# A change to a kernel

A Trainium2 kernel in raw Bass. Each change is traced through the code before it is run; then its result is given, and at the end why.

## The inputs

From the reference program:

~~~python
D_MODEL = 1024
BATCH = 1
SEQ = 1024
DEPTH = 2
GRID_W = 64
CTX_LEN = 256
N_MIXERS = 4
EPS = 1e-6
ROPE_THETA = 10000.0
BLOCK = 128
N_FOURIER_GROUPS = 4
FOURIER_GROUP = D_MODEL // N_FOURIER_GROUPS
CONV_WIDTH = 3
MLA_HEADS = 16
MLA_Q_RANK = 256
MLA_KV_RANK = 128
MLA_NOPE = 128
MLA_ROPE = 64
MLA_V = 128
MLA_SCALE = (MLA_NOPE + MLA_ROPE) ** -0.5
GQA_Q_HEADS = 16
GQA_KV_HEADS = 4
GQA_GROUP = GQA_Q_HEADS // GQA_KV_HEADS
GQA_HEAD_DIM = 64
GQA_SCALE = GQA_HEAD_DIM ** -0.5
WINDOW = 128
N_EXPERTS = 16
N_EXPERT_GROUPS = 4
EXPERTS_PER_GROUP = N_EXPERTS // N_EXPERT_GROUPS
TOP_K = 2
EXPERT_FF = 256
N_FOURIER_LAYERS = (DEPTH + 3) // N_MIXERS
N_CONV_LAYERS = (DEPTH + 2) // N_MIXERS
N_MLA_LAYERS = (DEPTH + 1) // N_MIXERS
N_GQA_LAYERS = DEPTH // N_MIXERS
kernel_name = "hybrid_interleaved_diffusion_backbone"
~~~

The reference program's inputs, by name, type and shape:

~~~text
x: float32 [1, 1024, 1024]
c: float32 [1, 1024]
ctx: float32 [1, 256, 1024]
c_ctx: float32 [1024]
w_ada: float32 [2, 1024, 6144]
b_ada: float32 [2, 6144]
norm_mix: float32 [2, 1024]
norm_ffn: float32 [2, 1024]
fourier_w_out: float32 [1, 1024, 1024]
conv_w_in: float32 [1, 1024, 3072]
conv_w: float32 [1, 3, 1024]
conv_w_out: float32 [1, 1024, 1024]
mla_w_in: float32 [0, 1024, 448]
mla_q_norm: float32 [0, 256]
mla_kv_norm: float32 [0, 128]
mla_w_uq: float32 [0, 256, 3072]
mla_w_ukv: float32 [0, 128, 4096]
mla_q_gain: float32 [0, 192]
mla_k_gain: float32 [0, 192]
mla_w_out: float32 [0, 2048, 1024]
gqa_w_in: float32 [0, 1024, 1536]
gqa_q_gain: float32 [0, 64]
gqa_k_gain: float32 [0, 64]
gqa_sink: float32 [0, 16]
gqa_w_out: float32 [0, 1024, 1024]
router_w: float32 [1024, 16]
router_bias: float32 [16]
moe_w_gate: float32 [2, 16, 1024, 256]
moe_w_up: float32 [2, 16, 1024, 256]
moe_w_down: float32 [2, 16, 256, 1024]
~~~

## The kernel

This version passes the check below. Parts that the changes do not touch are left out, as marked.

~~~python
import numpy as np
from contextlib import ExitStack
import concourse.bass as bass
from concourse import mybir
P = 128
SEQ, D = 1024, 1024
NT = SEQ // P
NC = D // P
BANK = 512
GROUPS, GROUP = 4, 256
EXPERTS, EGROUPS, PER_GROUP, TOP = 16, 4, 4, 2
FF = 256
PAIRS = SEQ * TOP
MAX_SLOTS = (PAIRS + EXPERTS * (P - 1)) // P
ADA = 6 * D
ADA_BLOCK = 256
N_ADA = ADA // ADA_BLOCK
EPS = 1e-6
TILES = [(1, 2), (257, 2), (513, 2), (769, 2), (2, 4), (514, 4), (4, 8), (0, 8)]
N_FOLD = 384
# ... lines 21 to 35 left out
C_IDENT, C_ONES, C_LOWER, C_ROW = 0, 128, 256, 384
# ... lines 37 to 52 left out
def backbone(nc, x, c, w_ada, b_ada, norm_mix, norm_ffn, fourier_w_out, conv_w_in, conv_w, conv_w_out,
# ... lines 54 to 58 left out
    def sem(name):
        return top.enter_context(nc.semaphore(name))
    def width(shape):
        n = 4
        for k in shape[1:]:
            n *= k
        return n
    class Region:
        def __init__(self, start):
            self.at = start
        def put(self, name, shape, dt=f32):
            t = nc.alloc_sbuf_tensor_at(name, shape, dt, offset=self.at)
            self.at += (width(shape) + 31) // 32 * 32
            return t
# ... lines 73 to 76 left out
    X = keep.put("X", [P, NT, D])
    XS = [keep.put(f"XS{i}", [P, D]) for i in range(2)]
    ROWS = keep.put("ROWS", [P, 4, D])
    G1, GS2, SH2, G2 = (ROWS[:, i, :] for i in range(4))
    K = keep.put("K", [P, N_CONST])
    ident, ones, lower = (K[:, a:a + P] for a in (C_IDENT, C_ONES, C_LOWER))
    RW = keep.put("RW", [P, NC, EXPERTS])
# ... lines 84 to 86 left out
    SC = keep.put("SC", [P, NC])
    NM = keep.put("NM", [P, 2, NC])
    AC = keep.put("AC", [P, 3, NC])
    SHS = keep.put("SHS", [P, 2, GROUPS])
    SS, VAR, SD, RS, RT = (keep.put(n, [P, NT]) for n in ("SS", "VAR", "SD", "RS", "RT"))
    TOKI = keep.put("TOKI", [P, MAX_SLOTS], u32)
    WOF = keep.put("WOF", [P, MAX_SLOTS])
# ... lines 94 to 96 left out
    ada_at = keep.at
    ACC = keep.put("ACC", [P, ADA])
    WA = [keep.put(f"WA{i}", [P, NC, ADA_BLOCK]) for i in range(2)]
    fourier_at = keep.at
    NF = keep.put("NF", [P, D])
    phase = keep.at
    PT = Region(base).put("PT", [P, NC, 2, N_FREQ])
    r = Region(base + width(PT.shape))
    FAB = r.put("FAB", [P, 2, D])
    FAA = r.put("FAA", [P, 2, D])
    r = Region(fourier_at)
    XN = r.put("XN", [P, NT, D])
    fold_at = r.at
    FB = r.put("FB", [P, 4, D])
    fa_at = r.at
    FA = r.put("FA", [P, 4, D])
    TB = r.put("TB", [P, N_TABLE])
    ef_at = r.at
    EF = [r.put(f"EF{i}", [P, 2, 2, N_FREQ]) for i in range(2)]
    assert r.at <= base + width(arena.shape) - 32, (r.at - base, width(arena.shape))
    r = Region(fa_at)
    FAAB = r.put("FAAB", [P, D])
    FAAA = r.put("FAAA", [P, D])
    WAE = Region(ef_at).put("WAE", [P, 2, NC, ADA_BLOCK])
    FT = Region(fourier_at).put("FT", [P, NC, SEQ])
    WF = Region(fold_at).put("WF", [P, NC, D])
    VS = Region(ada_at - width(SQ.shape)).put("VS", [P, 2, N_FOLD])
    r = Region(phase)
    WGU = [r.put(f"WGU{i}", [P, NC, 2 * FF]) for i in range(2)]
    WD = [r.put(f"WD{i}", [P, FF // P, D]) for i in range(2)]
    slots_at = r.at
    XG = [r.put(f"XG{i}", [P, D]) for i in range(2)]
    XT = [r.put(f"XT{i}", [P, NC, P]) for i in range(2)]
    YO = [r.put(f"YO{i}", [P, D]) for i in range(2)]
# ... lines 131 to 146 stand in the diff
    ZT = r.put("ZT", [P, NC, SEQ])
    WIN = [r.put(f"WIN{i}", [P, NC, 3, P]) for i in range(2)]
    CB = [r.put(f"CB{i}", [P, BANK]) for i in range(2)]
    U = r.put("U", [P, SEQ + 2])
    Z = Region(base + width(X.shape)).put("Z", [P, SEQ])
    assert r.at <= base + width(arena.shape) - 32, (r.at - base, width(arena.shape))
    BB = Region(base + width(X.shape) + width(Z.shape)).put("BB", [P, SEQ])
    XN2 = Region(zt_at).put("XN2", [P, NT, D])
    WOUT = Region(phase).put("WOUT", [P, NC, D])
    PS = top.enter_context(nc.psum_tensor("PS", [P, 8, BANK], f32))
    def bank(i, n=1):
        return PS[:, i:i + n, :].rearrange("p b n -> p (b n)")
    h_dram = [nc.dram_tensor(f"h_dram{i}", [SEQ, D], f32, kind="Internal").ap() for i in range(2)]
    y_dram = [nc.dram_tensor(f"y_dram{i}", [MAX_SLOTS * P, D], f32, kind="Internal").ap() for i in range(2)]
    consts_in, small_in, c_in, tables_in = sem("consts_in"), sem("small_in"), sem("c_in"), sem("tables_in")
    bias_in, norm_row_in, out_done = (
        sem(n) for n in ("bias_in", "norm_row_in", "out_done"))
    wf_in = [sem(f"wf_in{i}") for i in range(GROUPS)]
    wout_in = [sem(f"wout_in{i}") for i in range(4)]
    x_in = [sem(f"x_in{i}") for i in range(4)]
    res_in = [sem(f"res_in{i}") for i in range(NT)]
    wa_in = [sem(f"wa_in{i}") for i in range(4)]
    win_in = [sem(f"win_in{i}") for i in range(2)]
    h_stored = [sem(f"h_stored{i}") for i in range(4)]
    gathered = [[sem(f"gathered{layer}_{i}") for i in range(2)] for layer in range(2)]
# ... lines 172 to 178 stand in the diff
     gu_mm, silu_g, he_ready, he_tr, heT_ready, yd_mm, yo_ready, added, xn2_ready, conv_tr, hT_act,
     hT_dve, cin_mm, cb_ready, bb_ready, u_ready, z_ready, u_zero) = (
        sem(n) for n in ("pt_scaled rs_ready scaled acc_clear wa_used silu_c sq_done var_ready sd_ready folds cols_mm cols_ready step1_mm "
                         "pt_act pt_dve ef_ready step2_mm vs_ready ft_act ft_dve rows_mm row_evac y_mm x_ready "
                         "h_ready h_tr hT_ready router_mm logits_sig mask_ready rank_mm hot_ready table_mm routed "
                         "xt_tr xt_act xt_dve gu_mm silu_g he_ready he_tr heT_ready yd_mm yo_ready added "
                         "xn2_ready conv_tr hT_act hT_dve cin_mm cb_ready bb_ready u_ready z_ready u_zero").split())
# ... lines 186 to 191 stand in the diff
    WA_ALL = [WA[0][:], WA[1][:], WAE[:, 0], WAE[:, 1]]
    ALWAYS = PAIRS // P // 2
    SLOTS_OF = [(MAX_SLOTS + 1) // 2, MAX_SLOTS // 2]
    def ada_columns(layer, b):
# ... lines 196 to 201 left out
    def _(sp):
        sp.dma_start(K[:], constants).then_inc(consts_in, 16)
        xv = x_rows.rearrange("(t p) d -> p t d", p=P)
        for q in range(4):
            sp.dma_start(XN[:, q, :], xv[:, q, :]).then_inc(x_in[q], 16)
            sp.dma_start(XN[:, q + 4, :], xv[:, q + 4, :]).then_inc(x_in[q], 16)
        sp.dma_start(TB[:], tables).then_inc(tables_in, 16)
        for b in range(ADA_MIXER):
            if b >= 4:
                sp.wait_ge(wa_used, b - 3)
            load_ada(sp, 0, b, b % 4)
        for par in range(2):
            sp.wait_ge(wa_used, ADA_MIXER - 3 + par)
            load_ada(sp, 0, ADA_MIXER + par, par)
        with sp.Fori(ADA_MIXER // 2 + 1, N_ADA // 2) as i:
            for par in range(2):
                sp.wait_ge(wa_used, 2 * i + par - 1)
# ... lines 219 to 221 left out
        def load_gate_up(layer, e, par):
            for j, w in enumerate((moe_w_gate, moe_w_up)):
                src = w[layer].rearrange("e d f -> (e d) f")[ds(e * D, D), :].rearrange("(c p) f -> p c f", p=P)
                sp.dma_start(WGU[par][:, :, j * FF:(j + 1) * FF], src).then_inc(wgu_in[par], 16)
        def load_down(layer, e, par):
            src = moe_w_down[layer].rearrange("e f d -> (e f) d")[ds(e * FF, FF), :].rearrange("(f p) d -> p f d", p=P)
            sp.dma_start(WD[par][:], src).then_inc(wd_in[par], 16)
        def store_y(layer, s, par):
            sp.dma_start(y_dram[layer][ds(s * P, P), :], YO[par][:]).then_inc(y_stored[par], 16)
        def slot(layer, s, par, first=False, load2=True, load1=True):
# ... lines 232 to 244 left out
        for layer in range(2):
            for m in range(NT):
                sp.wait_ge(h_ready, layer * NT + m + 1)
                sp.dma_start(h_dram[layer][m * P:(m + 1) * P, :], H[m % 4][:]).then_inc(h_stored[m % 4], 16)
            sp.wait_ge(routed, layer + 1)
# ... lines 250 to 257 left out
            def skip_pair(i):
                sp.wait_ge(yo_ready, 2 * i + layer * MAX_SLOTS)
                for par in range(2):
# ... lines 261 to 265 left out
                    sp.wait_ge(y_stored[par], i * 16 + n * 16)
# ... lines 267 to 272 left out
            if layer == 0:
                with sp.Fori(0, ADA_MIXER // 2) as i:
                    for k in range(2):
                        slot(layer, 2 * i + (1 + k), 1 - k)
                        sp.wait_ge(wa_used, 2 * i + (N_ADA + k - 1))
# ... lines 278 to 286 left out
            with sp.Else():
                sp.wait_ge(wd_in[0], (PAIR_LOOPS + 1 + layer * SLOTS_OF[0]) * 16)
                sp.sem_inc(wd_in[0], 16)
                sp.wait_ge(yo_ready, 2 * PAIR_LOOPS + layer * MAX_SLOTS)
                for s in range(2 * PAIR_LOOPS, MAX_SLOTS):
                    sp.wait_ge(y_stored[s % 2], (s // 2 + layer * SLOTS_OF[s % 2]) * 16)
                    store_y(layer, s, s % 2)
            if layer == 0:
                def load_win(j, par):
                    src = conv_w_in[0].rearrange("(c p) (s n) -> p c s n", p=P, s=3)
                    for s in range(3):
                        sp.dma_start(WIN[par][:, :, s, :], src[:, :, s, ds(j * P, P)]).then_inc(win_in[par], 16)
                def load_ada_pair(j):
                    for k in range(2):
# ... lines 301 to 307 stand in the diff
                    for k in range(2):
                        sp.wait_ge(cin_mm, 4 * i + (2 * k - 2))
                        load_win(2 * i + k, k)
                        load_ada_pair(2 * i + (k - 1))
                load_ada_pair(NC - 1)
                sp.wait_ge(cin_mm, 2 * NC)
                for q in range(4):
                    sp.dma_start(WOUT[:, 2 * q:2 * q + 2, :],
                                 conv_w_out[0, 2 * q * P:2 * (q + 1) * P, :].rearrange("(j p) n -> p j n", p=P)
                                 ).then_inc(wout_in[q], 16)
        for m, (first, step) in enumerate(TILES):
            sp.wait_ge(added, 2 * NT + 2 * (m + 1))
            sp.dma_start(out_rows[ds(first, P, step=step), :], X[:, m, :]).then_inc(out_done, 16)
        sp.wait_ge(out_done, 16 * NT)
    @block.gpsimd
    def _(pool):
# ... lines 324 to 335 left out
        for layer in range(2):
# ... lines 337 to 341 left out
            pool.wait_ge(routed, layer + 1)
# ... lines 343 to 351 left out
                with pool.If(used > 2 * i):
                    for s in slots:
                        slot(layer, s, s % 2)
            for par in range(2):
# ... lines 356 to 366 stand in the diff
        def link(ins):
            count[0] += 1
            ins.then_inc(act_step, 1)
            act.wait_ge(act_step, count[0])
        with nc.allow_non_contiguous_dma(reason="vectors by channel, a few KB"):
            act.dma_start(CC[:], c[0].rearrange("(p k) -> p k", k=NC)).then_inc(c_in, 16)
            for i in range(2):
                act.dma_start(NM[:, i, :], norm_mix[i].rearrange("(k p) -> p k", p=P)).then_inc(small_in, 16)
            act.dma_start(RW[:], router_w.rearrange("(k p) e -> p k e", p=P)).then_inc(small_in, 16)
            act.dma_start(RB[:], router_bias.partition_broadcast(P)).then_inc(small_in, 16)
            for t in range(3):
# ... lines 378 to 395 stand in the diff
        def pt_evac(dt):
            act.wait_ge(step1_mm, dt + 1)
            nc.scalar.activation(PT[:, dt, :, 0:256], bank(dt % 2).rearrange("p (s n) -> p s n", s=2),
                                 ACT.Copy).then_inc(pt_act, 1)
# ... lines 400 to 427 left out
        for ch in range(4, NC):
            mix_evac(ch)
        act.wait_ge(ef_ready, GROUPS)
        for m, (first, step) in enumerate(TILES):
            act.dma_start(X[:, m, :], x_rows[ds(first, P, step=step), :]).then_inc(res_in[m], 16)
        def row_evac_act(n, row, b):
            act.wait_ge(rows_mm, n)
# ... lines 435 to 459 stand in the diff
                nc.scalar.activation(XT[par][:, 0:4, :].rearrange("p c n -> p (c n)"), bank(0),
                                     ACT.Copy).then_inc(xt_act, 1)
            def slot(s, par, more=True):
                b = layer * MAX_SLOTS
# ... lines 464 to 478 left out
            act.wait_ge(routed, layer + 1)
            used = slots_used(act)
            done = layer * MAX_SLOTS + 2
            with act.Fori(ALWAYS, PAIR_LOOPS) as i:
# ... lines 483 to 485 left out
                with act.Else():
                    act.wait_ge(xt_act, 2 * i + done)
# ... lines 488 to 490 left out
                slot(MAX_SLOTS - 2, 1)
                slot(MAX_SLOTS - 1, 0, more=False)
            with act.Else():
                act.wait_ge(xt_act, 2 * PAIR_LOOPS + done)
# ... lines 495 to 504 stand in the diff
                                         scale=AC[:, 1, ch:ch + 1], bias=AC[:, 0, ch:ch + 1]).then_inc(hT_act, 1)
                def cin_evac(q, half, first=False):
                    b = 3 * half
                    act.wait_ge(cin_mm, q + 1)
                    if not first:
                        act.wait_ge(u_ready, q - 1)
                    nc.scalar.activation(CB[half][:], bank(b), ACT.Copy).then_inc(cb_ready, 1)
                    if not first:
                        act.wait_ge(z_ready, j_of(q, half))
                    nc.scalar.activation(BB[:, half * BANK:(half + 1) * BANK], bank(b + 2),
# ... lines 515 to 524 left out
                row_evac_act(5, G1, 6)
                row_evac_act(6, SH2, 4)
                act.wait_ge(row_evac, 7)
                row_evac_act(8, G2, 4)
    @block.vector
    def _(dve):
        V = nc.vector
        count = [0]
        def link(ins):
# ... lines 534 to 550 stand in the diff
        V.tensor_tensor(FB[:], XN[:, 0:4, :], XN[:, 4:8, :], ALU.subtract).then_inc(folds, 1)
        link(V.tensor_tensor(FA[:], XN[:, 0:4, :], XN[:, 4:8, :], ALU.add))
        V.tensor_tensor(FAB[:], FA[:, 0:2, :], FA[:, 2:4, :], ALU.subtract).then_inc(folds, 1)
        link(V.tensor_tensor(FAA[:], FA[:, 0:2, :], FA[:, 2:4, :], ALU.add))
        dve.wait_ge(folds, 2)
        V.tensor_tensor(FAAB[:], FAA[:, 0, :], FAA[:, 1, :], ALU.subtract).then_inc(folds, 1)
        V.tensor_tensor(FAAA[:], FAA[:, 0, :], FAA[:, 1, :], ALU.add).then_inc(folds, 1)
        def ada_block(dst, par, loads, step_at):
            dve.wait_ge(wa_in[par], loads * 16)
            for k in range(NC):
                ins = V.scalar_tensor_tensor(out=dst, in0=WA_ALL[par][:, k, :], scalar=SC[:, k:k + 1], in1=dst,
                                             op0=ALU.mult, op1=ALU.add)
                if k < NC - 1:
                    ins.then_inc(dve_step, 1)
                    dve.wait_ge(dve_step, step_at + (k + 1))
            ins.then_inc(wa_used, 1)
        def ada_first(b):
            ada_block(ACC[:, b * ADA_BLOCK:(b + 1) * ADA_BLOCK], b % 2, (b - ADA_MIXER) // 2 + 1 + ADA_EARLY, count[0])
            count[0] += NC - 1
# ... lines 570 to 582 left out
        link(V.scalar_tensor_tensor(out=AC[:, 1, :], in0=bank(6)[:, NC:2 * NC], scalar=1.0, in1=NM[:, 0, :],
                                    op0=ALU.add, op1=ALU.mult))
# ... lines 585 to 589 left out
        V.tensor_scalar(SHS[:], SHS[:], at_zero, None, ALU.mult).then_inc(cols_ready, 1)
        dve.wait_ge(cols_ready, 1)
        def ef(g):
# ... lines 593 to 596 left out
            for i in range(2):
                ins = V.scalar_tensor_tensor(out=EF[g % 2][:, i], in0=b, scalar=AC[:, 1 + i, 2 * g + 1:2 * g + 2],
# ... lines 599 to 601 left out
            V.tensor_tensor(zero, zero, SHS[:, :, g], ALU.add).then_inc(ef_ready, 1)
        def mix_evac(ch):
# ... lines 604 to 609 left out
            V.tensor_tensor(FT[:, ch, 767:639:-1], u[:, 256:384], v[:, 256:384], ALU.add).then_inc(ft_dve, 1)
# ... lines 611 to 616 left out
        for ch in range(4, NC):
            mix_evac(ch)
        for b in range(4):
            ada_first(ADA_MIXER + b)
        def residual(n, m, b):
            dve.wait_ge(y_mm, n + 1)
            if n >= 2:
# ... lines 624 to 636 stand in the diff
            V.scalar_tensor_tensor(out=GS2, in0=bank(b, 2), scalar=1.0, in1=NF[:], op0=ALU.add,
# ... lines 638 to 655 stand in the diff
                return a.rearrange("p m (g e) -> p (m g) e", g=EGROUPS)
            def tiny(i, n):
                return TINY[:, i, 0:n]
            def over_e(a, n):
# ... lines 660 to 664 left out
            first, second, m1, m2 = t3(5), t3(6), t3(7), t3(8)
            link(V.tensor_tensor(biased, scores, RB[:, None, :].to_broadcast([P, NT, EXPERTS]), ALU.add))
            def first_of(dst, src, best, n, prio_b, shape):
                link(V.tensor_tensor(eq_of(n), src, best, ALU.is_equal))
# ... lines 669 to 688 left out
            link(V.tensor_tensor(g4(m1), g4(first), over_e(in_group, MG), ALU.mult))
            link(V.tensor_tensor(g4(m2), g4(second), over_e(in_group, MG), ALU.mult))
            both = t3(9)
            V.tensor_tensor(both, m1, m2, ALU.add).then_inc(mask_ready, 1)
            for i, mk in enumerate((m1, m2)):
                link(V.tensor_tensor(t3(10 + i), mk, scores, ALU.mult))
                link(V.tensor_reduce(tiny(8 + i, NT), t3(10 + i), X_AXIS, ALU.add))
            link(V.tensor_tensor(tiny(10, NT), tiny(8, NT), tiny(9, NT), ALU.add))
            link(V.reciprocal(tiny(11, NT), tiny(10, NT)))
            for i in range(TOP):
# ... lines 699 to 706 stand in the diff
            counts = tiny(12, EXPERTS)
            link(V.tensor_tensor(counts, before[:, NT - 1, :], total[:, NT - 1, :], ALU.add))
            over = t3(15).rearrange("p m e -> p (m e)").rearrange("p (e j) -> p e j", j=NT)
            link(V.tensor_tensor(over, counts[:, :, None].to_broadcast([P, EXPERTS, NT]),
                                 K[:, None, C_STEP:C_STEP + NT].to_broadcast([P, EXPERTS, NT]), ALU.is_gt))
            n_slots, start, end = tiny(13, EXPERTS), tiny(14, EXPERTS), tiny(15, EXPERTS)
            link(V.tensor_reduce(n_slots, over, X_AXIS, ALU.add))
            lower_e = SMALL[:, 16:18].rearrange("p a m e -> p (a m e)").rearrange("p (e k) -> p e k", k=EXPERTS)
            link(V.tensor_tensor(lower_e, n_slots[:, None, :].to_broadcast([P, EXPERTS, EXPERTS]),
                                 K[:, C_TRI:C_TRI + EXPERTS ** 2].rearrange("p (e k) -> p e k", k=EXPERTS), ALU.mult))
            link(V.tensor_reduce(start, lower_e, X_AXIS, ALU.add))
            link(V.tensor_tensor(end, start, n_slots, ALU.add))
            ended = SMALL[:, 18:23].rearrange("p a m e -> p (a m e)")[:, 0:MAX_SLOTS * EXPERTS].rearrange(
# ... lines 720 to 741 left out
            A = TOP * NT
            V.tensor_tensor(ROWHOT[:], row_f[:, :, None].to_broadcast([P, A, P]),
                            K[:, None, C_ROW:C_ROW + P].to_broadcast([P, A, P]), ALU.is_equal).then_inc(hot_ready, 1)
            link(V.tensor_tensor(SLOTHOT[:, :, 1, :], slot_f[:, :, None].to_broadcast([P, A, MAX_SLOTS]),
                                 K[:, None, C_SLOT:C_SLOT + MAX_SLOTS].to_broadcast([P, A, MAX_SLOTS]), ALU.is_equal))
            for i in range(TOP):
                V.tensor_tensor(SLOTHOT[:, i * NT:(i + 1) * NT, 0, :], SLOTHOT[:, i * NT:(i + 1) * NT, 1, :],
                                K[:, C_TOKEN:C_TOKEN + NT][:, :, None].to_broadcast([P, NT, MAX_SLOTS]),
                                ALU.mult).then_inc(hot_ready, 1)
            dve.wait_ge(hot_ready, 5 * layer + 3)
            for i in range(TOP):
                V.tensor_tensor(SLOTHOT[:, i * NT:(i + 1) * NT, 1, :], SLOTHOT[:, i * NT:(i + 1) * NT, 1, :],
# ... lines 754 to 761 stand in the diff
                V.tensor_copy(HET[par][:].rearrange("p f n -> p (f n)"), bank(3)[:, 0:FF]).then_inc(heT_ready, 1)
            def gated(s, par):
                dve.wait_ge(silu_g, s + (b + 1))
                V.tensor_tensor(HE[par][:], SG[:], bank(2)[:, FF:2 * FF], ALU.mult).then_inc(he_ready, 1)
# ... lines 766 to 768 left out
            def y_evac(s, par, stored, never_stored=False):
                dve.wait_ge(yd_mm, s + (b + 1))
                if not never_stored:
                    dve.wait_ge(y_stored[par], stored * 16 + layer * SLOTS_OF[par] * 16)
                V.scalar_tensor_tensor(out=YO[par][:], in0=bank(4, 2), scalar=WOF[:, ds(s, 1)], in1=G2,
                                       op0=ALU.mult, op1=ALU.mult).then_inc(yo_ready, 1)
# ... lines 775 to 828 left out
                dve.sem_inc(yo_ready, 3)
            if layer == 0:
                dve.wait_ge(cols_mm, 2)
                link(V.tensor_copy(AC[:, 0, :], bank(6)[:, 0:NC]))
# ... lines 833 to 848 stand in the diff
                    for at, (a, n, tok, step) in enumerate(((0, 2 * P, 2, 4), (2 * P, P, 4, 8), (3 * P, P, 0, 8))):
                        ins = V.tensor_scalar(HT[:, ch, tok:SEQ:step], src[:, a:a + n], AC[:, 1, ch:ch + 1],
                                              AC[:, 0, ch:ch + 1], ALU.mult, ALU.add)
                    ins.then_inc(hT_dve, 1)
# ... lines 853 to 856 left out
                with dve.Fori(0, NC) as j:
                    for half in range(2):
                        dve.wait_ge(cb_ready, 2 * j + (half + 1))
                        V.tensor_tensor(U[:, 1 + half * BANK:1 + (half + 1) * BANK], CB[half][:],
                                        bank(3 * half + 1), ALU.mult).then_inc(u_ready, 1)
                    dve.wait_ge(u_ready, 2 * j + 2)
                    at = j * per_block + count[0]
                    V.tensor_scalar(Z[:], U[:, 1:SEQ + 1], CW[:, 1, ds(j, 1)], None, ALU.mult).then_inc(dve_step, 1)
                    dve.wait_ge(dve_step, at + 1)
                    V.scalar_tensor_tensor(out=Z[:], in0=U[:, 0:SEQ], scalar=CW[:, 0, ds(j, 1)], in1=Z[:],
                                           op0=ALU.mult, op1=ALU.add).then_inc(dve_step, 1)
                    dve.wait_ge(dve_step, at + 2)
                    V.scalar_tensor_tensor(out=Z[:], in0=U[:, 2:SEQ + 2], scalar=CW[:, 2, ds(j, 1)], in1=Z[:],
                                           op0=ALU.mult, op1=ALU.add).then_inc(dve_step, 1)
                    dve.wait_ge(dve_step, at + 3)
                    dve.wait_ge(bb_ready, 2 * j + 2)
                    V.tensor_tensor(ZT[:, ds(j, 1), :].rearrange("p a n -> p (a n)"), Z[:], BB[:],
                                    ALU.mult).then_inc(z_ready, 1)
                    dve.wait_ge(z_ready, j + 1)
                    for k in range(2):
                        ada_block(ACC[:, ds((2 * j + (ADA_MIXER + k)) * ADA_BLOCK, ADA_BLOCK)], k,
                                  j + (ADA_LOADS + ADA_MIXER // 2 + 1), j * per_block + (3 + k * (NC - 1) + count[0]))
# ... lines 879 to 886 stand in the diff
        def columns():
            for j in range(2 * NC):
                ins = T.matmul(bank(6)[:, j:j + 1], ACC[:, j * P:(j + 1) * P], ones[:, 0:1], start=True, stop=True)
            ins.then_inc(cols_mm, 1)
        def row(piece, b):
            for h in range(2):
                ins = T.matmul(bank(b + h), ones, ACC[:, piece * D + h * BANK:piece * D + (h + 1) * BANK],
                               start=True, stop=True)
            ins.then_inc(rows_mm, 1)
        def step1(dt):
            if dt >= 2:
                pe.wait_ge(pt_act, 2 * dt - 3)
            cs = slice(dt * P, (dt + 1) * P)
# ... lines 900 to 912 left out
            T.matmul(bank(3)[:, 0:256], FAAA[:, cs], TB[:, 2816:3072], start=True, stop=True).then_inc(step1_mm, 1)
        def step2(g):
            pe.wait_ge(ef_ready, g + 1)
            for r in range(2):
# ... lines 917 to 924 left out
                for i in range(2):
                    at = N_FOLD + i * P
                    T.matmul(bank(b + i)[:, N_FOLD:BANK], cos, e[:, 0, at:at + P], start=True, stop=False)
                    T.matmul(bank(b + i)[:, N_FOLD:BANK], msin, e[:, 1, at:at + P], start=False, stop=True)
                T.matmul(bank(b + 1)[:, 0:N_FOLD], sin, e[:, 1, 0:N_FOLD], start=True, stop=True).then_inc(step2_mm, 1)
# ... lines 930 to 932 left out
            step1(dt)
        pe.wait_ge(wa_used, ADA_MIXER)
        columns()
        for g in range(GROUPS):
# ... lines 937 to 943 stand in the diff
            for ch in range(NC):
                if m == 0 and ch % 2 == 0:
                    pe.wait_ge(wf_in[ch // 2], 16)
                for h in range(2):
                    ins = T.matmul(bank(b + h), FT[:, ch, m * P:(m + 1) * P], WF[:, ch, h * BANK:(h + 1) * BANK],
                                   start=ch == 0, stop=ch == NC - 1)
            ins.then_inc(y_mm, 1)
# ... lines 951 to 991 stand in the diff
                pe.wait_ge(gathered[layer][par], nth * 16)
                for ch in range(NC):
                    ins = T.transpose(bank(0, 2)[:, ch * P:(ch + 1) * P], XG[par][:, ch * P:(ch + 1) * P], ident)
                ins.then_inc(xt_tr, 1)
            def gate_up(s, par, nth):
                pe.wait_ge(xt_act, s + (b0 + 1))
                pe.wait_ge(xt_dve, s + (b0 + 1))
                pe.wait_ge(wgu_in[par], nth * 32 + layer * SLOTS_OF[par] * 32)
                for ch in range(NC):
                    ins = T.matmul(bank(2), XT[par][:, ch, :], WGU[par][:, ch, :], start=ch == 0, stop=ch == NC - 1)
                ins.then_inc(gu_mm, 1)
            def hidden_transposes(s, par):
                for f in range(FF // P):
                    ins = T.transpose(bank(3)[:, f * P:(f + 1) * P], HE[par][:, f * P:(f + 1) * P], ident)
                ins.then_inc(he_tr, 1)
            def down(s, par, nth):
                pe.wait_ge(heT_ready, s + (b0 + 1))
                pe.wait_ge(wd_in[par], nth * 16 + layer * SLOTS_OF[par] * 16)
                for h in range(2):
                    for f in range(FF // P):
                        ins = T.matmul(bank(4 + h), HET[par][:, f, :], WD[par][:, f, h * BANK:(h + 1) * BANK],
                                       start=f == 0, stop=f == FF // P - 1)
                ins.then_inc(yd_mm, 1)
# ... lines 1015 to 1023 left out
            pe.wait_ge(routed, layer + 1)
# ... lines 1025 to 1056 left out
            if layer == 0:
                pe.wait_ge(wa_used, N_ADA + ADA_MIXER)
                columns()
                pe.wait_ge(xn2_ready, NT)
                for ch in range(NC):
# ... lines 1062 to 1064 left out
                    for m in range(NT):
                        ins = T.transpose(bank(2 * (ch % 2), 2)[:, m * P:(m + 1) * P],
                                          XN2[:, m, ch * P:(ch + 1) * P], ident)
                    ins.then_inc(conv_tr, 1)
                pe.wait_ge(hT_act, NC)
                pe.wait_ge(hT_dve, NC)
                def cin(j_plus, par, half, wait_free):
# ... lines 1072 to 1074 left out
                    for slot_b, s in enumerate((1, 2, 0)):
                        for ch in range(NC):
                            ins = T.matmul(bank(3 * half + slot_b), WIN[par][:, ch, s, :],
                                           HT[:, ch, half * BANK:(half + 1) * BANK], start=ch == 0, stop=ch == NC - 1)
                    ins.then_inc(cin_mm, 1)
# ... lines 1080 to 1088 left out
                pe.wait_ge(wa_used, 2 * N_ADA)
                row(2, 6)
                pe.wait_ge(bb_ready, 2 * NC)
                row(3, 4)
                pe.wait_ge(row_evac, 5)
                row(4, 6)
# ... lines 1095 to 1112 stand in the diff
def kernel(**inputs):
    import numpy as _np
    import concourse.bacc as _bacc
    from concourse import mybir as _mybir
# ... lines 1117 to 1120 left out
    for name, value in given:
        a = _np.ascontiguousarray(value)
        arrays[f"in_{name}_dram"] = a
        args.append(nc.dram_tensor(f"in_{name}_dram", a.shape, _mybir.dt.from_np(a.dtype), kind="ExternalInput").ap())
# ... lines 1125 to 1128 left out
~~~

## The check

Each version is built for the chip and then run in the instruction-level simulator with its race detector on. The run must end, and the outputs must be finite and agree with the reference within bounds. A version can fail by a data race, a semaphore race, a deadlock, NaN or inf, wrong values, a read of memory that it has not written, or a refusal by the build. The simulator fills memory that was never written with NaN and refuses most reads of bytes that still belong to an earlier tile. The race detector takes semaphore waits and drains, with what follows from them, as order. Queue order serves between TensorE's matmuls and transposes, except in the row-tile case below; on another engine it does not order a compute instruction's write after an earlier compute instruction's read, whatever the distance. It also counts as data races, when nothing orders them, two engines on one PSUM bank and 32-partition quadrant, reads included; two matmuls from different row tiles of one tiling mode into one bank and quadrant; and two Pool instructions in which different Q7 cores both read or both write the same 16 partitions, the cores being counted from each operand's start partition. A wait on an engine's compute instruction covers its earlier compute instructions. Most reads of SBUF or PSUM bytes last written under another tensor's name are refused, padding included.

## Change 1, to the kernel above

~~~diff
--- before.py
+++ after.py
@@ -131,16 +131,16 @@
     HE = [r.put(f"HE{i}", [P, FF]) for i in range(2)]
     HET = [r.put(f"HET{i}", [P, FF // P, P]) for i in range(2)]
     SG = r.put("SG", [P, FF])
-    r = Region(slots_at)
+    r = Region(phase + 2 * width(FT.shape))
     H = [r.put(f"H{i}", [P, D]) for i in range(4)]
     HTM = [r.put(f"HTM{i}", [P, NC, P]) for i in range(2)]
-    ROWHOT = r.put("ROWHOT", [P, TOP * NT, P])
-    SLOTHOT = r.put("SLOTHOT", [P, TOP * NT, 2, MAX_SLOTS])
     r = Region(phase)
     SMALL = r.put("SMALL", [P, 24, NT, EXPERTS])
     TINY = r.put("TINY", [P, 24, 40])
+    ROWHOT = r.put("ROWHOT", [P, TOP * NT, P])
+    SLOTHOT = r.put("SLOTHOT", [P, TOP * NT, 2, MAX_SLOTS])
     assert r.at <= base + width(arena.shape) - 32, (r.at - base, width(arena.shape))
-    CG = [Region(phase + 4096 * i).put(f"CG{i}", [P, D]) for i in range(4)]
+    CG = [Region(phase + 4096 * i).put(f"CG{i}", [P, D]) for i in range(8)]
     r = Region(phase)
     HT = r.put("HT", [P, NC, SEQ])
     zt_at = r.at
@@ -172,7 +172,7 @@
     wgu_in = [sem(f"wgu_in{i}") for i in range(2)]
     wd_in = [sem(f"wd_in{i}") for i in range(2)]
     y_stored = [sem(f"y_stored{i}") for i in range(2)]
-    cg_in = [sem(f"cg_in{i}") for i in range(4)]
+    cg_in = [sem(f"cg_in{i}") for i in range(8)]
     (pt_scaled, rs_ready, scaled, acc_clear, wa_used, silu_c, sq_done, var_ready, sd_ready, folds, cols_mm, cols_ready, step1_mm, pt_act,
      pt_dve, ef_ready, step2_mm, vs_ready, ft_act, ft_dve, rows_mm, row_evac, y_mm, x_ready, h_ready, h_tr,
      hT_ready, router_mm, logits_sig, mask_ready, rank_mm, hot_ready, table_mm, routed, xt_tr, xt_act, xt_dve,
@@ -186,6 +186,7 @@
     act_step, dve_step = sem("act_step"), sem("dve_step")
     block = top.enter_context(nc.Block())
     PAIR_LOOPS = (MAX_SLOTS - 3) // 2
+    NORMS = ((0, 1, 2, 3), (4, 5), (6,), (7,))
     ADA_MIXER = 2 * D // ADA_BLOCK
     ADA_EARLY = ADA_MIXER // 4
     ADA_LOADS = ADA_EARLY + (N_ADA - ADA_MIXER) // 2
@@ -301,7 +302,8 @@
                         sp.wait_ge(wa_used, 2 * j + (N_ADA + ADA_MIXER + k - 1))
                         load_ada(sp, 1, 2 * j + (ADA_MIXER + k), k)
                 load_ada_pair(0)
-                sp.wait_ge(added, 2 * NT)
+                for par in range(2):
+                    sp.wait_ge(y_stored[par], 16 * SLOTS_OF[par])
                 load_win(0, 0)
                 load_win(1, 1)
                 with sp.Fori(1, NC // 2) as i:
@@ -356,11 +358,11 @@
                 pool.wait_ge(y_stored[par], 16 * SLOTS_OF[par] * (layer + 1))
             for q in range(TOP * NT):
                 n = layer * TOP * NT + q
-                if q >= 4:
-                    pool.wait_ge(added, n - 3)
-                pool.indirect_dma_start(out=CG[q % 4][:], out_offset=None, in_=y_dram[layer],
+                if q >= 8:
+                    pool.wait_ge(added, n - 7)
+                pool.indirect_dma_start(out=CG[q % 8][:], out_offset=None, in_=y_dram[layer],
                                         in_offset=bass.IndirectOffsetOnAxis(ap=POSI[:, q % 2, q // 2:q // 2 + 1], axis=0)
-                                        ).then_inc(cg_in[q % 4], 16)
+                                        ).then_inc(cg_in[q % 8], 16)
     @block.scalar
     def _(act):
         count = [0]
@@ -378,18 +380,21 @@
                 act.dma_start(CW[:, t, :], conv_w[0, t].rearrange("(k p) -> p k", p=P)).then_inc(small_in, 16)
         act.wait_ge(c_in, 16)
         nc.scalar.activation(SC[:], CC[:], ACT.Silu).then_inc(silu_c, 1)
-        def squares(src, m, done):
-            count[0] += 1
+        norms = {"squares": 0, "roots": 0}
+        def squares(src, m):
+            norms["squares"] += 1
             nc.scalar.activation(SQ[:], src, ACT.Square, accum_out=SS[:, m:m + 1]).then_inc(sq_done, 1)
-            act.wait_ge(sq_done, done)
-        def root(n):
-            act.wait_ge(var_ready, n + 1)
-            nc.scalar.activation(SD[:], VAR[:], ACT.Sqrt).then_inc(sd_ready, 1)
+            act.wait_ge(sq_done, norms["squares"])
+        def root(tiles=range(NT)):
+            cols = slice(tiles[0], tiles[-1] + 1)
+            norms["roots"] += 1
+            act.wait_ge(var_ready, norms["roots"])
+            nc.scalar.activation(SD[:, cols], VAR[:, cols], ACT.Sqrt).then_inc(sd_ready, 1)
         for q in range(4):
             act.wait_ge(x_in[q], 32)
-            squares(XN[:, q, :], q, 2 * q + 1)
-            squares(XN[:, q + 4, :], q + 4, 2 * q + 2)
-        root(0)
+            squares(XN[:, q, :], q)
+            squares(XN[:, q + 4, :], q + 4)
+        root()
         act.wait_ge(rs_ready, 1)
         for t in (6, 3, 7):
             nc.scalar.activation(XN[:, t, :], XN[:, t, :], ACT.Copy, scale=RS[:, t:t + 1]).then_inc(scaled, 1)
@@ -435,25 +440,40 @@
             nc.scalar.activation(row, bank(b, 2), ACT.Copy).then_inc(row_evac, 1)
         row_evac_act(1, G1, 6)
         for layer in range(2):
-            for m in range(NT):
+            def square_of(m):
                 act.wait_ge(x_ready, layer * NT + m + 1)
-                squares(X[:, m, :], m, NT * (1 + 2 * layer) + m + 1)
-            root(1 + 2 * layer)
-            if layer == 0:
-                act.dma_start(NF[:], norm_ffn[0].partition_broadcast(P)).then_inc(norm_row_in, 16)
-                row_evac_act(2, SH2, 4)
-                act.wait_ge(row_evac, 3)
-                row_evac_act(4, G2, 4)
-                act.wait_ge(row_evac, 4)
-                act.dma_start(NF[:], norm_ffn[1].partition_broadcast(P)).then_inc(norm_row_in, 16)
-            for m in range(NT):
+                squares(X[:, m, :], m)
+            def transposed(m):
                 act.wait_ge(h_tr, layer * NT + m + 1)
                 if m >= 2:
                     act.wait_ge(router_mm, layer * NT + m - 1)
-                nc.scalar.activation(HTM[m % 2][:].rearrange("p c n -> p (c n)"), bank(2 * (m % 2), 2),
+                nc.scalar.activation(HTM[m % 2][:].rearrange("p c n -> p (c n)"), bank(4, 2),
                                      ACT.Copy).then_inc(hT_ready, 1)
+            for m in range(4):
+                square_of(m)
+            if layer == 0:
+                act.dma_start(NF[:], norm_ffn[0].partition_broadcast(P)).then_inc(norm_row_in, 16)
+                row_evac_act(2, SH2, 4)
+            square_of(4)
+            if layer == 0:
+                act.wait_ge(row_evac, 3)
+                row_evac_act(4, G2, 4)
+                act.dma_start(NF[:], norm_ffn[1].partition_broadcast(P)).then_inc(norm_row_in, 16)
+            square_of(5)
+            root(NORMS[0])
+            root(NORMS[1])
+            transposed(0)
+            transposed(1)
+            square_of(6)
+            for m in range(2, 6):
+                transposed(m)
+            root(NORMS[2])
+            transposed(6)
+            square_of(7)
+            root(NORMS[3])
+            transposed(7)
             act.wait_ge(router_mm, (layer + 1) * NT)
-            nc.scalar.activation(SMALL[:, 0].rearrange("p m e -> p (m e)"), bank(4)[:, 0:P],
+            nc.scalar.activation(SMALL[:, 0].rearrange("p m e -> p (m e)"), bank(6)[:, 0:P],
                                  ACT.Sigmoid).then_inc(logits_sig, 1)
             def xt_evac(s, par):
                 act.wait_ge(xt_tr, s + (layer * MAX_SLOTS + 1))
@@ -495,10 +515,11 @@
                 act.sem_inc(silu_g, 2)
                 act.sem_inc(xt_act, 1)
             if layer == 0:
-                for m in range(NT):
-                    act.wait_ge(added, 2 * (m + 1))
-                    squares(X[:, m, :], m, 2 * NT + m + 1)
-                root(2)
+                for tiles in NORMS:
+                    for m in tiles:
+                        act.wait_ge(added, 2 * (m + 1))
+                        squares(X[:, m, :], m)
+                    root(tiles)
                 for ch in range(NC):
                     act.wait_ge(conv_tr, ch + 1)
                     nc.scalar.activation(HT[:, ch, 1:SEQ:2], bank(2 * (ch % 2)), ACT.Identity,
@@ -534,17 +555,22 @@
             count[0] += 1
             ins.then_inc(dve_step, 1)
             dve.wait_ge(dve_step, count[0])
-        def rstd(n):
-            dve.wait_ge(sq_done, NT * (n + 1))
-            V.tensor_scalar(VAR[:], SS[:], 1.0 / D, EPS, ALU.mult, ALU.add).then_inc(var_ready, 1)
-            dve.wait_ge(sd_ready, n + 1)
-            link(V.reciprocal(RS[:], SD[:]))
-            link(V.tensor_tensor(RT[:], RS[:], RS[:], ALU.mult))
-            link(V.tensor_tensor(RT[:], RT[:], VAR[:], ALU.mult))
-            link(V.tensor_scalar(RT[:], RT[:], -0.5, 1.5, ALU.mult, ALU.add))
-            V.tensor_tensor(RS[:], RS[:], RT[:], ALU.mult).then_inc(rs_ready, 1)
-            dve.wait_ge(rs_ready, n + 1)
-        rstd(0)
+        norms = {"squares": 0, "roots": 0}
+        def rstd(tiles=range(NT)):
+            cols = slice(tiles[0], tiles[-1] + 1)
+            var, rs, rt = VAR[:, cols], RS[:, cols], RT[:, cols]
+            norms["squares"] += len(tiles)
+            norms["roots"] += 1
+            dve.wait_ge(sq_done, norms["squares"])
+            V.tensor_scalar(var, SS[:, cols], 1.0 / D, EPS, ALU.mult, ALU.add).then_inc(var_ready, 1)
+            dve.wait_ge(sd_ready, norms["roots"])
+            link(V.reciprocal(rs, SD[:, cols]))
+            link(V.tensor_tensor(rt, rs, rs, ALU.mult))
+            link(V.tensor_tensor(rt, rt, var, ALU.mult))
+            link(V.tensor_scalar(rt, rt, -0.5, 1.5, ALU.mult, ALU.add))
+            V.tensor_tensor(rs, rs, rt, ALU.mult).then_inc(rs_ready, 1)
+            dve.wait_ge(rs_ready, norms["roots"])
+        rstd()
         for t in (0, 4, 1, 5, 2):
             V.tensor_scalar(XN[:, t, :], XN[:, t, :], RS[:, t:t + 1], None, ALU.mult).then_inc(scaled, 1)
         dve.wait_ge(scaled, NT)
@@ -624,13 +650,6 @@
                 dve.wait_ge(x_ready, n - 1)
             link(V.tensor_tensor(XS[m % 2][:], bank(b, 2), G1, ALU.mult))
             V.tensor_tensor(X[:, m, :], X[:, m, :], XS[m % 2][:], ALU.add).then_inc(x_ready, 1)
-        dve.wait_ge(row_evac, 1)
-        for m in range(NT):
-            dve.wait_ge(res_in[m], 16)
-            residual(m, m, 2 * (m % 2))
-            if m < 6:
-                for b in range(2):
-                    ada_first(ADA_MIXER + 4 + 2 * m + b)
         def scale_row(layer, n, b):
             dve.wait_ge(norm_row_in, 16 * (layer + 1))
             dve.wait_ge(rows_mm, n)
@@ -638,18 +657,41 @@
                                    op1=ALU.mult).then_inc(row_evac, 1)
         for layer in range(2):
             n0 = layer * NT
-            rstd(1 + 2 * layer)
-            if layer == 0:
-                dve.wait_ge(row_evac, 2)
-                scale_row(0, 3, 6)
-            dve.wait_ge(row_evac, 4 * (layer + 1))
-            for m in range(NT):
+            def branch_added(m):
+                if layer == 0:
+                    if m == 0:
+                        dve.wait_ge(row_evac, 1)
+                    dve.wait_ge(res_in[m], 16)
+                residual(n0 + m, m, 2 * (m % 2))
+                if layer == 0 and m < 4:
+                    for b in range(3):
+                        ada_first(ADA_MIXER + 4 + 3 * m + b)
+            def hidden(m):
                 if m >= 4:
                     dve.wait_ge(h_stored[m % 4], 16 * (2 * layer + 1))
                     dve.wait_ge(h_tr, n0 + m - 3)
                 link(V.scalar_tensor_tensor(out=H[m % 4][:], in0=X[:, m, :], scalar=RS[:, m:m + 1], in1=GS2,
                                             op0=ALU.mult, op1=ALU.mult))
                 V.tensor_tensor(H[m % 4][:], H[m % 4][:], SH2, ALU.add).then_inc(h_ready, 1)
+            for m in range(5):
+                branch_added(m)
+            if layer == 0:
+                dve.wait_ge(row_evac, 2)
+                scale_row(0, 3, 6)
+            branch_added(5)
+            rstd(NORMS[0])
+            dve.wait_ge(row_evac, 4 * layer + 3)
+            for m in range(4):
+                hidden(m)
+            branch_added(6)
+            rstd(NORMS[1])
+            hidden(4)
+            hidden(5)
+            rstd(NORMS[2])
+            hidden(6)
+            branch_added(7)
+            rstd(NORMS[3])
+            hidden(7)
             def t3(i):
                 return SMALL[:, i]
             def g4(a):
@@ -699,8 +741,8 @@
                 link(V.tensor_tensor(tiny(8 + i, NT), tiny(8 + i, NT), tiny(11, NT), ALU.mult))
             dve.wait_ge(rank_mm, layer + 1)
             posn, total, before = t3(12), t3(13), t3(14)
-            link(V.tensor_copy(posn.rearrange("p m e -> p (m e)"), bank(5)[:, 0:P]))
-            link(V.tensor_copy(total.rearrange("p m e -> p (m e)"), bank(5)[:, P:2 * P]))
+            link(V.tensor_copy(posn.rearrange("p m e -> p (m e)"), bank(7)[:, 0:P]))
+            link(V.tensor_copy(total.rearrange("p m e -> p (m e)"), bank(7)[:, P:2 * P]))
             link(V.memset(before[:, 0, :], 0.0))
             for m in range(1, NT):
                 link(V.tensor_tensor(before[:, m, :], before[:, m - 1, :], total[:, m - 1, :], ALU.add))
@@ -754,8 +796,8 @@
                                 tiny(8 + i, NT)[:, :, None].to_broadcast([P, NT, MAX_SLOTS]),
                                 ALU.mult).then_inc(hot_ready, 1)
             dve.wait_ge(table_mm, layer + 1)
-            link(V.tensor_copy(TOKI[:], bank(6)[:, 0:MAX_SLOTS]))
-            V.tensor_copy(WOF[:], bank(6)[:, MAX_SLOTS:2 * MAX_SLOTS]).then_inc(routed, 1)
+            link(V.tensor_copy(TOKI[:], bank(5)[:, 0:MAX_SLOTS]))
+            V.tensor_copy(WOF[:], bank(5)[:, MAX_SLOTS:2 * MAX_SLOTS]).then_inc(routed, 1)
             b = layer * MAX_SLOTS
             def heT_evac(s, par):
                 dve.wait_ge(he_tr, s + (b + 1))
@@ -833,16 +875,18 @@
                 V.scalar_tensor_tensor(out=AC[:, 1, :], in0=bank(6)[:, NC:2 * NC], scalar=1.0, in1=NM[:, 1, :],
                                        op0=ALU.add, op1=ALU.mult).then_inc(cols_ready, 1)
                 dve.wait_ge(cols_ready, 2)
-            for q in range(TOP * NT):
-                n = layer * TOP * NT + q
-                dve.wait_ge(cg_in[q % 4], 16 * (4 * layer + q // 4 + 1))
-                if q % 2:
-                    dve.wait_ge(added, n)
-                V.tensor_tensor(X[:, q // 2, :], X[:, q // 2, :], CG[q % 4][:], ALU.add).then_inc(added, 1)
-            if layer == 0:
-                rstd(2)
-                for m in range(NT):
-                    V.tensor_scalar(XN2[:, m, :], X[:, m, :], RS[:, m:m + 1], None, ALU.mult).then_inc(xn2_ready, 1)
+            for tiles in NORMS:
+                for q in range(2 * tiles[0], 2 * tiles[-1] + 2):
+                    n = layer * TOP * NT + q
+                    dve.wait_ge(cg_in[q % 8], 16 * (2 * layer + q // 8 + 1))
+                    if q % 2:
+                        dve.wait_ge(added, n)
+                    V.tensor_tensor(X[:, q // 2, :], X[:, q // 2, :], CG[q % 8][:], ALU.add).then_inc(added, 1)
+                if layer == 0:
+                    rstd(tiles)
+                    for m in tiles:
+                        V.tensor_scalar(XN2[:, m, :], X[:, m, :], RS[:, m:m + 1], None, ALU.mult).then_inc(xn2_ready, 1)
+            if layer == 0:
                 for ch in range(NC):
                     dve.wait_ge(conv_tr, ch + 1)
                     src = bank(2 * (ch % 2) + 1)
@@ -879,8 +923,6 @@
                 count[0] += per_block * NC
                 dve.wait_ge(row_evac, 6)
                 scale_row(1, 7, 6)
-                for m in range(NT):
-                    residual(NT + m, m, 2 * (m % 2))
     @block.tensor
     def _(pe):
         T = nc.tensor
@@ -937,7 +979,7 @@
             step2(g)
         pe.wait_ge(ft_dve, NC)
         pe.wait_ge(ft_act, NC)
-        for m in range(NT):
+        def fourier_out(m):
             b = 2 * (m % 2)
             if m >= 2:
                 pe.wait_ge(x_ready, m - 1)
@@ -951,41 +993,64 @@
             if m == 0:
                 pe.wait_ge(wa_used, ADA_MIXER + D // ADA_BLOCK)
                 row(2, 6)
-        pe.wait_ge(wa_used, N_ADA)
-        row(3, 4)
-        pe.wait_ge(row_evac, 1)
-        row(4, 6)
-        pe.wait_ge(row_evac, 2)
-        row(5, 4)
+            if m == 4:
+                pe.wait_ge(wa_used, N_ADA)
+                row(3, 4)
+                pe.wait_ge(row_evac, 1)
+                row(4, 6)
+            if m == 5:
+                pe.wait_ge(row_evac, 2)
+                row(5, 4)
+        def conv_out(m):
+            b = 2 * (m % 2)
+            if m >= 2:
+                pe.wait_ge(x_ready, NT + m - 1)
+            first, step = TILES[m]
+            last = first + (P - 1) * step + 1
+            for ch in range(NC):
+                if m == 0 and ch % 2 == 0:
+                    pe.wait_ge(wout_in[ch // 2], 16)
+                for h in range(2):
+                    ins = T.matmul(bank(b + h), ZT[:, ch, first:last:step], WOUT[:, ch, h * BANK:(h + 1) * BANK],
+                                   start=ch == 0, stop=ch == NC - 1)
+            ins.then_inc(y_mm, 1)
         for layer in range(2):
             n0, b0 = layer * NT, layer * MAX_SLOTS
-            if layer == 0:
-                pe.wait_ge(row_evac, 4)
-            pe.wait_ge(x_ready, n0 + NT)
+            mixer_out = conv_out if layer else fourier_out
             def router(m):
                 pe.wait_ge(hT_ready, n0 + m + 1)
                 for ch in range(NC):
-                    ins = T.matmul(bank(4)[:, m * EXPERTS:(m + 1) * EXPERTS], HTM[m % 2][:, ch, :], RW[:, ch, :],
+                    ins = T.matmul(bank(6)[:, m * EXPERTS:(m + 1) * EXPERTS], HTM[m % 2][:, ch, :], RW[:, ch, :],
                                    start=ch == 0, stop=ch == NC - 1)
                 ins.then_inc(router_mm, 1)
-            for m in range(NT):
+            def hidden_transposed(m):
+                if m == 0:
+                    pe.wait_ge(row_evac, 4 * (layer + 1))
+                else:
+                    pe.wait_ge(hT_ready, n0 + m)
                 pe.wait_ge(h_ready, n0 + m + 1)
-                if m >= 2:
-                    pe.wait_ge(hT_ready, n0 + m - 1)
                 for ch in range(NC):
-                    ins = T.transpose(bank(2 * (m % 2), 2)[:, ch * P:(ch + 1) * P], H[m % 4][:, ch * P:(ch + 1) * P],
-                                      ident)
+                    ins = T.transpose(bank(4, 2)[:, ch * P:(ch + 1) * P], H[m % 4][:, ch * P:(ch + 1) * P], ident)
                 ins.then_inc(h_tr, 1)
-                if m >= 1:
-                    router(m - 1)
-            router(NT - 1)
+            for m in range(NT - 1):
+                mixer_out(m)
+            hidden_transposed(0)
+            for m in range(5):
+                hidden_transposed(m + 1)
+                router(m)
+            mixer_out(NT - 1)
+            router(5)
+            hidden_transposed(6)
+            router(6)
+            hidden_transposed(7)
+            router(7)
             both = SMALL[:, 9].rearrange("p m e -> p (m e)")
             pe.wait_ge(mask_ready, layer + 1)
-            T.matmul(bank(5)[:, 0:P], lower, both, start=True, stop=True)
-            T.matmul(bank(5)[:, P:2 * P], ones, both, start=True, stop=True).then_inc(rank_mm, 1)
+            T.matmul(bank(7)[:, 0:P], lower, both, start=True, stop=True)
+            T.matmul(bank(7)[:, P:2 * P], ones, both, start=True, stop=True).then_inc(rank_mm, 1)
             pe.wait_ge(hot_ready, 5 * (layer + 1))
             for a in range(TOP * NT):
-                ins = T.matmul(bank(6)[:, 0:2 * MAX_SLOTS], ROWHOT[:, a, :], SLOTHOT[:, a].rearrange("p k s -> p (k s)"),
+                ins = T.matmul(bank(5)[:, 0:2 * MAX_SLOTS], ROWHOT[:, a, :], SLOTHOT[:, a].rearrange("p k s -> p (k s)"),
                                start=a == 0, stop=a == TOP * NT - 1)
             ins.then_inc(table_mm, 1)
             def transposes(s, par, nth):
@@ -1095,18 +1160,6 @@
                 pe.wait_ge(row_evac, 6)
                 row(5, 4)
                 pe.wait_ge(z_ready, NC)
-                for m, (first, step) in enumerate(TILES):
-                    b = 2 * (m % 2)
-                    if m >= 2:
-                        pe.wait_ge(x_ready, NT + m - 1)
-                    last = first + (P - 1) * step + 1
-                    for ch in range(NC):
-                        if m == 0 and ch % 2 == 0:
-                            pe.wait_ge(wout_in[ch // 2], 16)
-                        for h in range(2):
-                            ins = T.matmul(bank(b + h), ZT[:, ch, first:last:step], WOUT[:, ch, h * BANK:(h + 1) * BANK],
-                                           start=ch == 0, stop=ch == NC - 1)
-                    ins.then_inc(y_mm, 1)
     top.close()
 INPUTS = ["x", "c", "w_ada", "b_ada", "norm_mix", "norm_ffn", "fourier_w_out", "conv_w_in", "conv_w", "conv_w_out",
           "router_w", "router_bias", "moe_w_gate", "moe_w_up", "moe_w_down"]
~~~

### Trace

1. Hunks, in order.
 - Allocations: H and HTM move to `phase + 2 * width(FT.shape)`; ROWHOT and SLOTHOT follow TINY; CG grows from 4 to 8 buffers.
 - `cg_in` becomes 8 semaphores, and NORMS is added.
 - SP: `load_win` waits on `y_stored` instead of `added`.
 - Pool: the gather depth goes from 4 to 8.
 - ACT: `squares` and `root` keep their own counts, and `root` takes a column range. The layer loop interleaves squares, both NF loads, row evacuations, roots and transpose evacuations. Transposes use banks 4-5, logits bank 6.
 - DVE: `rstd` works by group, residuals merge into the layer loop, ranks are read from bank 7 and the table from bank 5. Combine and XN2 go by group.
 - PE: `fourier_out` and `conv_out` are interleaved with rows, hidden transposes and the router. The old conv output loop is removed.

2. Space, in offsets from `phase`.
 - FT is 4*8*1024 = 32768 bytes, so H starts at 65536 and ends at 81920; HTM ends at 90112.
 - SMALL is 12288, TINY 3840 and ROWHOT 8192. With MAX_SLOTS = 4080 // 128 = 31, SLOTHOT is 3968, so the group ends at 28288.
 - Eight CG buffers end at 32768. WIN already reaches 65536 + 24576 = 90112 and more buffers follow it, so H and HTM need no new extent.

3. Does H now collide with live MoE buffers? WGU and WD take 49152, XG and XT reach 65536, so YO, HE, HET and SG lie where H is. YO is written after `yd_mm`, which follows gathered rows. The Pool lines that make the gather wait for `h_stored` are left out. PE's reads of H precede `routed`. No printed line shows a fault.

4. Row counts in layer 0.
 - `row(2,6)` gives rows_mm 1 after m = 0. `row(3,4)` gives 2 and `row(4,6)` gives 3 after m = 4; `row(5,4)` gives 4 after m = 5.
 - row_evac runs G1 = 1, SH2 = 2, GS2 = 3, G2 = 4. ACT's wait for 3 therefore includes DVE's `scale_row(0, 3, 6)`, which closes the second NF load against its reader.
 - `hidden` needs 3 (7 in layer 1), which covers GS2 and SH2. `hidden_transposed(0)` waits for `row_evac, 4 * (layer + 1)` before using banks 4-5, so those banks are free.

5. Can the new interleaving lock?
 - DVE does branch_added 0-4, scale_row, 5, then rstd of four. ACT's root follows square 5, which needs x_ready 6, already supplied.
 - PE's mixer_out(6) needs x_ready 5. Hidden 4 and 5 need h_tr 1 and 2, given by PE after h_ready 1 and 2 and hT_ready 1.
 - ACT's transposed(5) needs router_mm 4; PE has router(3) done by then. root(NORMS[2]) follows, then hidden(6).
 - mixer_out(7) comes after router(4), waiting x_ready 6. No cycle appears.

6. The two NF loads have moved earlier. What is under NF?
 - `fourier_at = keep.at`, then `NF = keep.put("NF", [P, D])`, then `phase = keep.at`. NF is thus fourier_at .. +4096.
 - `FT = Region(fourier_at).put("FT", [P, NC, SEQ])` starts at the same byte. FT[:, 0, :] is 1024 fp32 = 4096 bytes, exactly NF's bytes.
 - When is FT last read? `fourier_out(m)` reads `FT[:, ch, m * P:(m + 1) * P]` for every ch, hence ch = 0, through m = 7.

7. When does the load start? After the four `square_of` calls, ACT has waited x_ready 4 and sq_done, then issues `act.dma_start(NF[:], norm_ffn[0].partition_broadcast(P))`. x_ready 4 comes from branch_added(3), which waited y_mm 4, so only fourier_out 0 to 3 are known finished. Before the change this load followed `root(1)`, whose var_ready needed 16 squares and so all eight x_ready. That order is gone.

8. Is something else holding the load behind fourier_out(4)? That block waits only x_ready 3, then reads FT[:, 0, 512:640]. ACT waits on neither y_mm 5 nor x_ready 5 before the DMA. PE waits on no norm_row_in. So the DMA write of NF columns 512-639 and that matmul read touch the same bytes with no order either way. fourier_out(5), waiting x_ready 4, and fourier_out(6), waiting x_ready 5, are equally unordered: branch_added(4) precedes scale_row on DVE.

9. What of fourier_out(7)? It waits x_ready 6, from branch_added(5), which on DVE comes after `scale_row(0, 3, 6)` and its `dve.wait_ge(norm_row_in, 16)`. Its read of FT[:, 0, 896:1024] therefore always follows the NF write: norm weights stand where channel 0 should be. This read is ordered after the first load, but of bytes last written as NF. It comes later than the conflict in step 8.

10. Remaining places.
 - SMALL overlaps FT, but its first write waits router_mm 8, after mixer_out(7) in PE order.
 - CG: q = 8 waits added n - 7 = 1, the consumer of buffer 0; DVE's threshold 16*(2*layer + q//8 + 1) counts two uses per layer.
 - WIN overlaps YO, HE and the tensors after them; `y_stored[par] >= 16 * SLOTS_OF[par]` covers the final stores.
 - XN2 lies at 32768-65536, apart from CG.
 - Layer 1: WOUT and ZT end at 65536, below H, and SMALL is written after conv_out(7). The NF loads occur only in layer 0.
 - Table bank 5 is used after all transposes are evacuated, since the logits depend on them.

11. Forecast. The NF load overwrites channel 0 of FT while fourier_out(4) to (7) still need it. Two outcomes compete: an unordered write and read (blocks 4-6), and a stale-name read (block 7, certain on every schedule). Block 4 probably reads its channel 0 before the DMA lands, and that pair is unordered on any schedule, so the race should be met first; a refused read is the runner-up.

Verdict before the run: it fails with a data race (chance of passing: 3 in 100).

### Result

The version failed with a data race.

~~~text
RaceCondition: Single-core race (core 0)
WRITE(NF_75) without proper synchronization with prior op READ(FT_88) which is PE instruction #196, but this WRITE is only synchronized with PE instructions through #194. The current op is SDMA packets on HWDGE queue of Activation (qActDynamicHW) engines 0,1,2,3,4,5,6,7,8,9,10,11,12,13,14,15 (#20 on engine 0).
Prior Instruction I-4413 :  PE Matmult out=[dt.float32@PS_set+512:[[4096, 128], [1, 512]]] in=[dt.float32@WF_89_set+512:[[8192, 128], [1, 512]], dt.float32@FT_88_set+512:[[8192, 128], [1, 128]]] start_tensor_calc=True stop_tensor_calc=False tile_size=(128, 128) tile_position=(0, 0) 
Current Instruction I-1925 : ACT DMACopy wait:S[sq_done]>=12 out=[dt.float32@NF_75_set:[[1024, 128], [1, 1024]]] in=[dt.float32@in_norm_ffn_dram_set:[[0, 128], [1, 1024]]] queue=qActDynamicHW mode=Copy oob_is_err=True cce_op=AluOpType.bypass single_packet=False ant_dge_precooked=True  update:S[norm_row_in]+=16
~~~

## Trying a fix

Steps 6 to 8 found this fault. WRITE(NF_75), waiting sq_done 12, is norm_ffn[0]'s load after square_of(3); READ(FT_88), PE #196 behind the covered #194, reads FT[:, 0, 512:640] in fourier_out(4). The second load repeats the slip, so both need a remedy.

~~~diff
--- before.py
+++ after.py
@@ -121,4 +121,5 @@
     FT = Region(fourier_at).put("FT", [P, NC, SEQ])
     WF = Region(fold_at).put("WF", [P, NC, D])
+    NFS = [Region(fourier_at + 2 * width(FT.shape)).put("NF0", [P, D]), NF]
     VS = Region(ada_at - width(SQ.shape)).put("VS", [P, 2, N_FOLD])
     r = Region(phase)
@@ -453,5 +454,5 @@
                 square_of(m)
             if layer == 0:
-                act.dma_start(NF[:], norm_ffn[0].partition_broadcast(P)).then_inc(norm_row_in, 16)
+                act.dma_start(NFS[0][:], norm_ffn[0].partition_broadcast(P)).then_inc(norm_row_in, 16)
                 row_evac_act(2, SH2, 4)
             square_of(4)
@@ -459,5 +460,4 @@
                 act.wait_ge(row_evac, 3)
                 row_evac_act(4, G2, 4)
-                act.dma_start(NF[:], norm_ffn[1].partition_broadcast(P)).then_inc(norm_row_in, 16)
             square_of(5)
             root(NORMS[0])
@@ -471,4 +471,6 @@
             transposed(6)
             square_of(7)
+            if layer == 0:
+                act.dma_start(NFS[1][:], norm_ffn[1].partition_broadcast(P)).then_inc(norm_row_in, 16)
             root(NORMS[3])
             transposed(7)
@@ -654,5 +656,5 @@
             dve.wait_ge(norm_row_in, 16 * (layer + 1))
             dve.wait_ge(rows_mm, n)
-            V.scalar_tensor_tensor(out=GS2, in0=bank(b, 2), scalar=1.0, in1=NF[:], op0=ALU.add,
+            V.scalar_tensor_tensor(out=GS2, in0=bank(b, 2), scalar=1.0, in1=NFS[layer][:], op0=ALU.add,
                                    op1=ALU.mult).then_inc(row_evac, 1)
         for layer in range(2):
~~~

NF0 takes the 4096 bytes between WF's end and H's start: TB is dead there once step2 is done, and XT[1] comes after routed. The second load now follows x_ready 8, hence y_mm 8 and FT's last read; ACT's wait for row_evac 3 still orders its increment after DVE's first norm_row_in wait. The interleaving stays. The remaining risk is a second fault, perhaps where CG now covers WGU1 or in left-out lines. Chance of passing: 80 in 100.

The patched version passed the check.

The pass confirms that `NF0` and the later second load remove the conflict; the patched version was not run on a chip. It cures the fault by giving layer 0's row other bytes and ordering the write of `NF` after `FT`'s last read. The first load stays early. The second gives up the earlier place that the change gave it, and 4096 more bytes hold a row for a time. Neither the separate row nor the later second load was tested alone.

## Why change 1 failed

The deciding rule is the checker's, from the message: a write must be synchronized with earlier reads of its bytes. Before the change `root(1)` stood in front of the load; its `rstd(1)` waited for `sq_done` 16, hence `x_ready` 8 and `y_mm` 8. A chip would be harmed too, by the code: DMA and TensorE run independently, and `fourier_out(7)` always reads channel 0 after `norm_row_in` reaches 16, so it gets norm weights.

The trace in hindsight. The forecast was right. Steps 6 to 8 decided it, and they hold. Step 3 rested on left-out Pool lines, as it said. Step 9's second fault, `fourier_out(7)` reading bytes last written as `NF`, was not reached, since the race stopped the run first. The patched version does not have it: `NF` is now written after `x_ready` 8. The deadlock and overlap checks of steps 5 and 10 are supported by the simulator pass of the patched version, which keeps those lines.

To carry over. When a change interleaves phases and moves a DMA load earlier, find every earlier tensor whose bytes overlap the destination and check that the waits before the load cover its last write and its last read, not just the reads of the earlier blocks.
